# A change to a kernel

A Trainium2 kernel in Tile. Each change is traced through the code before it is run; then its result is given, and at the end why.

## The inputs

From the reference program:

~~~python
D_MODEL = 1024
BATCH = 1
SEQ = 256
DEPTH = 2
N_A_LAYERS = DEPTH // 2
N_B_LAYERS = DEPTH - N_A_LAYERS
HEAD_DIM = 64
A_HEADS = D_MODEL // (2 * HEAD_DIM)
A_VDIM = 2 * HEAD_DIM
A_QK_WIDTH = A_HEADS * 2 * HEAD_DIM
A_V_WIDTH = A_HEADS * A_VDIM
B_HEADS = D_MODEL // HEAD_DIM
B_WIDTH = B_HEADS * HEAD_DIM
FFN_HIDDEN = 256 * ((8 * D_MODEL // 3 + 255) // 256)
BLOCK_Q = 128
NUM_BUCKETS = 32
MAX_DISTANCE = 128
N_MOD = 9
EPS = 1e-6
DEPTH_2 = 1
N_MEM = 256
SC_WIDTH = D_MODEL
SC_KERNEL = 3
CF_WIDTH = D_MODEL
CF_KERNEL = 31
XA_HEADS = 4
XA_HEAD_DIM = D_MODEL // XA_HEADS
PEER_HEADS = 8
PEER_NKEYS = 128
PEER_TOPK = 16
PEER_QDIM = 256
PEER_HALF = PEER_QDIM // 2
PEER_EXPERTS = PEER_NKEYS * PEER_NKEYS
PEER_CHUNK = 128
IN_COLS = 3 * SC_WIDTH + 2 * CF_WIDTH + 2 * D_MODEL
_drawn_inputs = setup_inputs
def setup_inputs(seed=0):
    out = dict(first_inputs(seed))
    for name, value in second_inputs(seed + 1).items():
        if name != "x":
            out[name + "_2"] = value
    return out
def setup_inputs(seed=0):
    import zlib
    import numpy as np
    out = dict(_drawn_inputs(seed))
    spreads = {}
    factors = {'norm_g': 3.036,
     'a_lambda': 4.542,
     'a_subln_g': 3.97,
     'kv_ada_b': 3.365,
     'kv_norm_g': 4.913,
     'cf_b_pw1_2': 4.069,
     'cf_conv_b_2': 2.688,
     'cf_ln_g_2': 3.91,
     'cf_ln_b_2': 4.441,
     'cf_b_pw2_2': 3.095,
     'norm_xa_g_2': 8.0,
     'norm_mem_g_2': 7.204,
     'final_norm_g_2': 8.036,
     'norm_peer_g_2': 8.0,
     'peer_u_2': 2.673}
    for name, (base, spread) in spreads.items():
        noise = np.random.default_rng([zlib.crc32(name.encode()), seed]).standard_normal(out[name].shape)
        drawn = base * np.exp(spread * noise) if base else spread * noise
        out[name] = __import__('jax').numpy.asarray(drawn.astype(out[name].dtype))
    for name, factor in factors.items():
        out[name] = (out[name] * factor).astype(out[name].dtype)
    return out
~~~

## The kernel

This version passes the check below. Parts that the changes do not touch are left out, as marked.

~~~python
import math
from contextlib import ExitStack, nullcontext
import numpy as np
import concourse.bass as bass
import concourse.tile as tile
from concourse import mybir
from concourse._compat import with_exitstack
F32 = mybir.dt.float32
F32R = mybir.dt.float32r
BF16 = mybir.dt.bfloat16
U32 = mybir.dt.uint32
AF = mybir.ActivationFunctionType
ALU = mybir.AluOpType
PSUM = bass.MemoryType.PSUM
D = 1024
T = 256
KT = 8
FH = 2816
FKT = FH // 128
EPS = 1e-6
BIG = 1e30
NEG = -3.0e38
NB = 32
LAM0 = 0.8 - 0.6 * math.exp(-0.3 * 0)
VEC = {}
_n = 0
for _name, _cnt in (
    ("norm_g", 48), ("ada_b", 144), ("kv_ada_b", 16), ("kv_norm_g", 8), ("final_g", 8),
    ("norm_mix_g_2", 8), ("cf_b_pw1_2", 16), ("sc_conv_w_2", 24), ("cf_conv_w_2", 248),
    ("cf_conv_b_2", 8), ("cf_ln_g_2", 8), ("cf_ln_b_2", 8), ("cf_b_pw2_2", 8),
    ("norm_xa_g_2", 8), ("norm_mem_g_2", 8), ("norm_peer_g_2", 8), ("a_subln_g", 1),
):
    VEC[_name] = (_n, _cnt)
    _n += _cnt
NVEC = _n
def t5_bucket(rel):
    n = np.maximum(rel, 0)
    me = NB // 2
    nf = np.maximum(n, 1).astype(np.float32)
    large = me + (np.log(nf / me) / math.log(128 / me) * (NB - me)).astype(np.int32)
    return np.where(n < me, n, np.minimum(large, NB - 1))
@with_exitstack
def forward(ctx: ExitStack, tc: tile.TileContext, io, out, tap=None):
    nc = tc.nc
    pe, act, dve, pool, sync = nc.tensor, nc.scalar, nc.vector, nc.gpsimd, nc.sync
    const = ctx.enter_context(tc.tile_pool(name="const", bufs=1))
    xp = ctx.enter_context(tc.tile_pool(name="xp", bufs=1))
    hp = ctx.enter_context(tc.tile_pool(name="hp", bufs=1))
    ps = ctx.enter_context(tc.tile_pool(name="ps", bufs=4, space=PSUM))
    wkp = [None]
    BANKS = {"mm": 3, "lg": 2, "pt": 1, "po": 2}
    def bank(tag, shape):
        return ps.tile(shape, F32, tag=tag, name=tag, bufs=BANKS[tag])
    def mm_bank(shape):
        return bank("mm", shape)
    def work(tag, shape, dt=F32, bufs=2, pool_=None):
        return (pool_ or wkp[0]).tile(shape, dt, tag=tag, name=tag, bufs=bufs)
    cst = const.tile([128, 4, 128], F32, name="cst")
    vec = const.tile([128, NVEC], F32, name="vec")
    xT = xp.tile([128, KT, T], F32, name="xT")
    ones = const.tile([128, 128], F32, name="ones")
    eps_c = const.tile([128, 1], F32, name="eps_c")
    dve.memset(ones, 1.0)
    dve.memset(eps_c, EPS)
    ident, flip, tri, iota = (cst[:, i, :] for i in range(4))
    def v(name, i=0, n=1):
        c = VEC[name][0] + i
        return vec[:, c:c + n]
    class Weights:
        def __init__(self, pool_, raw_bufs, bufs):
            self.p, self.rb, self.b = pool_, raw_bufs, bufs
            self.raw = None
        def pieces(self, src, n=2048):
            raw = self.p.tile([128, 2048], F32, tag="raw", name="raw", bufs=self.rb)
            sync.dma_start(out=raw[:, :n], in_=src)
            o = 0
            while o < n:
                m = min(1024, n - o)
                yield self.split(raw[:, o:o + m], m)
                o += m
        def split(self, r, m):
            hi = self.p.tile([128, 1024], F32R, tag="whi", name="whi", bufs=self.b)
            lo = self.p.tile([128, 1024], F32R, tag="wlo", name="wlo", bufs=self.b)
            act.activation(hi[:, :m], r, AF.Copy)
            dve.tensor_tensor(lo[:, :m], r, hi[:, :m], op=ALU.subtract)
            return hi, lo
    background = []
    rate = [1.0, 0.0]
    def step(n=1):
        for _ in range(n):
            while background:
                try:
                    next(background[0])
                    break
                except StopIteration:
                    background.pop(0)
    def tick():
        rate[1] += rate[0]
        while rate[1] >= 1.0:
            rate[1] -= 1.0
            step()
    def mm3(o, a, b, start, stop):
        pe.matmul(o, a[0], b[0], start=start, stop=False)
        pe.matmul(o, a[0], b[1], start=False, stop=False)
        pe.matmul(o, a[1], b[0], start=False, stop=stop)
    def sl(pair, *idx):
        return pair[0][idx], pair[1][idx]
    def blk(piece, k, n=128):
        return piece[0][:, k * n:(k + 1) * n], piece[1][:, k * n:(k + 1) * n]
    def split_into(pair_hi, pair_lo, src, func=AF.Copy, **kw):
        act.activation(pair_hi, src, func, **kw)
        dve.tensor_tensor(pair_lo, src, pair_hi, op=ALU.subtract)
    class Stat:
        def __init__(self):
            self.ps = bank("po", [128, 2, 128])
            self.acc = None
            self.k = 0
        def add(self, ap):
            sq = work("sq", [128, T], bufs=3)
            act.activation(sq, ap, AF.Square)
            self.k += 1
            if self.k == KT:
                for t in range(2):
                    ts = slice(t * 128, t * 128 + 128)
                    pe.matmul(self.ps[:, t, :], self.acc[:, ts], ones, start=True, stop=False)
                    pe.matmul(self.ps[:, t, :], sq[:, ts], ones, start=False, stop=True)
            elif self.acc is None:
                self.acc = sq
            else:
                acc = work("sqa", [128, T], bufs=2)
                pool.tensor_tensor(acc, self.acc, sq, op=ALU.add)
                self.acc = acc
        def rstd(self):
            r = work("rstd", [128, 2], bufs=2)
            act.activation(r, self.ps[:, :, 0], AF.Sqrt, scale=1.0 / D, bias=eps_c)
            dve.reciprocal(r, r)
            return r
    def along_row(r):
        o = bank("pt", [128, T])
        for t in range(2):
            pe.matmul(o[:, t * 128:(t + 1) * 128], r[:, t:t + 1].to_broadcast([128, 128]), ident,
                      start=True, stop=True)
        return o
    def normed(src, r, a, b=None, pool_=None, tag="h"):
        p_ = pool_ or hp
        r = along_row(r)
        hi = p_.tile([128, KT, T], F32R, tag=tag + "hi", name="hi")
        lo = p_.tile([128, KT, T], F32R, tag=tag + "lo", name="lo")
        for k in range(KT):
            t = work("nt", [128, T], bufs=3)
            dve.scalar_tensor_tensor(t, src[:, k, :], a[:, k:k + 1], r, op0=ALU.mult, op1=ALU.mult)
            if b is None:
                split_into(hi[:, k, :], lo[:, k, :], t)
            else:
                act.activation(hi[:, k, :], t, AF.Identity, bias=b[:, k:k + 1])
                dve.scalar_tensor_tensor(lo[:, k, :], t, b[:, k:k + 1], hi[:, k, :],
                                         op0=ALU.add, op1=ALU.subtract)
        return hi, lo
    def fm_pair(p0, p1, h):
        o = [mm_bank([128, T]), mm_bank([128, T])]
        for k in range(KT):
            for oo, pp in zip(o, (p0, p1)):
                mm3(oo, blk(pp, k), sl(h, slice(None), k), k == 0, k == KT - 1)
        return o
    def fm_one(p, h):
        o = mm_bank([128, T])
        for k in range(KT):
            mm3(o, blk(p, k), sl(h, slice(None), k), k == 0, k == KT - 1)
        return o
    def proj_fm(W, name, h, consume, c0=0, c1=None, first=False):
        src = io[name]
        for c in range(c0, src.shape[0] if c1 is None else c1):
            it = W.pieces(src[c])
            if first and c == c0:
                for i, o in enumerate(fm_pair(next(it), next(it), h)):
                    consume(2 * c + i, o)
                tick()
                continue
            for i, p in enumerate(it):
                consume(2 * c + i, fm_one(p, h))
            tick()
    def proj_tm(W, src, h, dst):
        o = [mm_bank([128, T]), mm_bank([128, T])]
        it = W.pieces(src)
        for half in range(2):
            p = next(it)
            for kk in range(4):
                k = half * 4 + kk
                for t in range(2):
                    mm3(o[t], sl(h, slice(None), k, slice(t * 128, t * 128 + 128)),
                        blk(p, kk, 256), k == 0, k == KT - 1)
        for t in range(2):
            act.activation(dst[:, t, :], o[t], AF.Copy)
        tick()
    wsk = ExitStack()
    wp = wsk.enter_context(tc.tile_pool(name="wp", bufs=1))
    wkp[0] = wsk.enter_context(tc.tile_pool(name="wk", bufs=1))
    W = Weights(wp, 3, 4)
    xkv = wsk.enter_context(tc.tile_pool(name="xkv", bufs=1))
    xa_k = xkv.tile([128, KT, T], F32, name="xa_k")
    xa_v = xkv.tile([128, 2, D], F32, name="xa_v")
    first = ExitStack()
    adap = first.enter_context(tc.tile_pool(name="adap", bufs=1))
    msk = ExitStack()
    memp = msk.enter_context(tc.tile_pool(name="memp", bufs=1))
    memT = memp.tile([128, KT, T], F32, name="memT")
    sync.dma_start(out=memT, in_=io["memT"])
    sync.dma_start(out=vec, in_=io["vec"])
    sync.dma_start(out=cst, in_=io["cst"])
    cb = adap.tile([128, D], F32, name="cb")
    sync.dma_start(out=cb, in_=bass.AP(tensor=io["c"].tensor, offset=io["c"].offset, ap=[[0, 128], [1, D]]))
    act.activation(cb, cb, AF.Silu)
    mods = {}
    gate = [None]
    def after_gate():
        return tc.issue_after(gate[0].ins) if gate[0] is not None else nullcontext()
    def ada_part(src, chunk0, bias, name):
        acc = const.tile([128, KT], F32, name=f"acc_{name}")
        for c in range(4):
            raw = adap.tile([128, 2, D], F32, tag="araw", name="araw", bufs=2)
            sync.dma_start(out=raw, in_=src[chunk0 + c])
            for i in range(2):
                junk = adap.tile([128, D], BF16, tag="junk", name="junk", bufs=1)
                with after_gate():
                  dve.tensor_tensor_reduce(
                    out=junk, in0=raw[:, i, :], in1=cb, scale=1.0, scalar=0.0,
                    op0=ALU.mult, op1=ALU.add, accum_out=acc[:, 2 * c + i:2 * c + i + 1])
            if c < 3:
                yield
        m = const.tile([128, KT], F32, name=f"mod_{name}")
        dve.tensor_tensor(m, acc, bias, op=ALU.add)
        kind = name[-3:-1]
        if kind == "sc":
            g = v("kv_norm_g", 0, 8) if name[0] == "k" else v(
                "norm_g", (int(name[0]) * 3 + int(name[-1]) - 1) * 8, 8)
            dve.scalar_tensor_tensor(m, m, 1.0, g, op0=ALU.add, op1=ALU.mult)
        elif kind == "gt" and name[-1] != "2":
            dve.tensor_scalar(m, m, 0.5, None, op0=ALU.mult)
        mods[name] = m
        yield
    def ada_all():
        parts = [f"{k}{n}" for n in (1, 2, 3) for k in ("sh", "sc", "gt")]
        for layer in range(2):
            if layer == 1:
                for i, nm in enumerate(("k_sh1", "k_sc1")):
                    yield from ada_part(io["kv_ada"], 4 * i, v("kv_ada_b", 8 * i, 8), nm)
            for i, nm in enumerate(parts):
                yield from ada_part(io[f"ada{layer}"], 4 * i, v("ada_b", 72 * layer + 8 * i, 8),
                                    f"{layer}_{nm}")
    ada = ada_all()
    background.append(ada)
    def mod(name):
        while name not in mods:
            next(ada)
        return mods[name]
    st = Stat()
    for k in range(KT):
        st.add(memT[:, k, :])
    hm = normed(memT, st.rstd(), v("norm_mem_g_2", 0, 8))
    msk.close()
    sync.dma_start(out=xT, in_=io["xT"])
    def xa_k_evac(n, o):
        act.activation(xa_k[:, n, :], o, AF.Copy)
    proj_fm(W, "w_xk", hm, xa_k_evac, first=True)
    for c in range(4):
        proj_tm(W, io["w_xv"][c], hm, xa_v[:, :, c * 256:(c + 1) * 256])
    rate[0] = 0.73
    st = Stat()
    for k in range(KT):
        st.add(xT[:, k, :])
    last = [None]
    def residual(n, o, s, st):
        last[0] = dve.scalar_tensor_tensor(xT[:, n, :], o, s, xT[:, n, :], op0=ALU.mult, op1=ALU.add)
        st.add(xT[:, n, :])
    def ffn(f, h, gate):
        with tc.tile_pool(name="ff", bufs=1) as fp:
            ghi = fp.tile([128, FKT, T], F32R, name="ghi")
            glo = fp.tile([128, FKT, T], F32R, name="glo")
            src = io[f"ffn_in{f}"]
            for j in range(FKT):
                it = W.pieces(src[j])
                if j == 0:
                    og, ou = fm_pair(next(it), next(it), h)
                else:
                    og = fm_one(next(it), h)
                    ou = fm_one(next(it), h)
                sg = work("sil", [128, T], bufs=2)
                act.activation(sg, og, AF.Silu)
                pr = work("pr", [128, T], bufs=2)
                dve.tensor_tensor(pr, sg, ou, op=ALU.mult)
                split_into(ghi[:, j, :], glo[:, j, :], pr)
                tick()
            s = mod(gate)
            st = Stat()
            src = io[f"ffn_out{f}"]
            def stream():
                for c in range(src.shape[0]):
                    for p in W.pieces(src[c]):
                        for k in range(8):
                            yield blk(p, k)
                    tick()
            wb = stream()
            for n in range(KT):
                o = mm_bank([128, T])
                for k in range(FKT):
                    mm3(o, next(wb), (ghi[:, k, :], glo[:, k, :]), k == 0, k == FKT - 1)
                residual(n, o, s[:, n:n + 1], st)
        return st
    h = normed(xT, st.rstd(), mod("0_sc1"), mod("0_sh1"))
    st = ffn(0, h, "0_gt1")
    if tap:
        tap("x_ffn0", xT)
    rate[0] = 0.0
    with tc.tile_pool(name="aa", bufs=1) as ap_:
        h = normed(xT, st.rstd(), mod("0_sc2"), mod("0_sh2"))
        V = ap_.tile([128, 2, D], F32, name="V")
        TB = ap_.tile([128, 8, 256], F32, name="TB")
        oh = ap_.tile([32, 384], F32, tag="w", name="oh", bufs=2)
        rb = ap_.tile([32, 8], F32, name="rb")
        sync.dma_start(out=oh, in_=io["t5"])
        sync.dma_start(out=rb, in_=io["rel_bias"])
        mrow = ap_.tile([8, 384], F32, tag="wT", name="mrow", bufs=2)
        pool.memset(mrow[:, 0:256], 0.0)
        pool.memset(mrow[:, 256:384], BIG)
        pf = bank("lg", [8, 384])
        pe.matmul(pf, rb, oh, start=True, stop=True)
        gneg = ap_.tile([8, 384], F32, tag="w", name="gneg", bufs=2)
        dve.scalar_tensor_tensor(gneg, pf, -1.0, mrow, op0=ALU.mult, op1=ALU.add)
        TF = ap_.tile([128, 8, 256], F32, tag="ohi", name="TF")
        for hd in range(8):
            s_ = gneg[hd:hd + 1, :]
            sync.dma_start(out=TF[:, hd, :],
                           in_=bass.AP(tensor=s_.tensor, offset=s_.offset,
                                       ap=[list(s_.ap[0]), [1, 128], [1, 256]]))
        for q in range(4):
            pb = bank("lg", [128, 2, 256])
            pe.matmul(pb, flip, TF[:, 2 * q:2 * q + 2, :], start=True, stop=True)
            act.activation(TB[:, 2 * q:2 * q + 2, :], pb, AF.Copy)
        lamb = ap_.tile([128, 4, 64], F32, name="lamb")
        la = io["a_lambda"]
        sync.dma_start(out=lamb, in_=bass.AP(tensor=la.tensor, offset=la.offset, ap=[[0, 128], [64, 4], [1, 64]]))
        lj = ap_.tile([128, 64], F32, name="lj")
        ls = ap_.tile([128, 2], F32, name="ls")
        for i in range(2):
            dve.tensor_tensor_reduce(out=lj, in0=lamb[:, 2 * i, :], in1=lamb[:, 2 * i + 1, :], scale=1.0,
                                     scalar=0.0, op0=ALU.mult, op1=ALU.add, accum_out=ls[:, i:i + 1])
        le = ap_.tile([128, 2], F32, name="le")
        act.activation(le, ls, AF.Exp)
        nlam = ap_.tile([128, 1], F32, name="nlam")
        dve.tensor_tensor(nlam, le[:, 1:2], le[:, 0:1], op=ALU.subtract)
        dve.tensor_scalar(nlam, nlam, -LAM0, None, op0=ALU.add)
        g08 = ap_.tile([128, 1], F32, name="g08")
        dve.tensor_scalar(g08, v("a_subln_g"), 1.0 - LAM0, None, op0=ALU.mult)
        ohi = ap_.tile([128, 8, 256], F32R, tag="ohi", name="ohi")
        olo = ap_.tile([128, 8, 256], F32R, name="olo")
        qk = {}
        qz = [ap_.tile([128, 2, 256], F32, name=f"qz{i}") for i in range(4)]
# ... lines 358 to 360 left out
        def a_q(n, o):
            t = qz[n % 4]
            for m in range(2):
                rows = slice(m * 64, m * 64 + 64)
                act.activation(t[rows, m, :], o[rows, :], AF.Copy, scale=-0.125)
            qk["q", n] = t
        def a_k(n, o):
            t = ap_.tile([128, 256], F32, tag="kT", name="kT", bufs=4)
            act.activation(t, o, AF.Copy)
            qk["k", n] = t
        def a_head(hd, ss):
            qT, kT = qk.pop(("q", hd)), qk.pop(("k", hd))
            e = ap_.tile([128, 2, 384], F32, tag="e", name="e", bufs=2)
            nmx = ap_.tile([128, 4], F32, tag="nmx", name="nmx", bufs=2)
            s = ap_.tile([128, 4], F32, tag="sm", name="sm", bufs=2)
# ... lines 376 to 386 left out
            rs = ap_.tile([128, 4], F32, tag="rs", name="rs", bufs=2)
            dve.reciprocal(rs, s)
            dve.tensor_scalar(rs[:, 2:4], rs[:, 2:4], nlam, None, op0=ALU.mult)
            w = ap_.tile([128, 384], F32, tag="w", name="w", bufs=2)
# ... lines 391 to 397 left out
            wT = ap_.tile([128, 384], F32, tag="wT", name="wT", bufs=2)
# ... lines 399 to 404 left out
            o = ap_.tile([128, 2, 128], F32, tag="on", name="on", bufs=4)
# ... lines 406 to 410 left out
        def a_out(hd, o, rr):
            for t in range(2):
                c = (hd % 2) * 2 + t
                dve.tensor_scalar(o[:, t, :], o[:, t, :], rr[:, c:c + 1], None, op0=ALU.mult)
            pt = bank("po", [128, 256])
            for t in range(2):
                pe.transpose(pt[:, t * 128:(t + 1) * 128], o[:, t, :], ident)
            act.activation(ohi[:, hd, :], pt, AF.Copy, scale=g08)
            dve.scalar_tensor_tensor(olo[:, hd, :], pt, g08, ohi[:, hd, :], op0=ALU.mult, op1=ALU.subtract)
        def a_v(c):
            proj_tm(W, io["a_v"][c], h, V[:, :, c * 256:(c + 1) * 256])
        late = []
        for g in range(4):
# ... lines 424 to 429 left out
            ss = ap_.tile([128, 4], F32, tag="ss", name="ss", bufs=2)
# ... lines 431 to 435 left out
            rr = ap_.tile([128, 4], F32, tag="rr", name="rr", bufs=2)
# ... lines 437 to 442 left out
        st = Stat()
# ... lines 444 to 448 left out
    gate[0] = last[0]
    st = ffn(1, h, "0_gt3")
# ... lines 451 to 454 left out
    bp = bsk.enter_context(tc.tile_pool(name="bp", bufs=1))
    kA = bp.tile([128, 16, T], F32, name="kA")
    vB = bp.tile([128, 2, D], F32, name="vB")
    FN = bp.tile([16, T], F32, name="FN")
# ... lines 459 to 461 left out
    with tc.tile_pool(name="kvp", bufs=1) as kp:
        hk = normed(xT, r, mod("k_sc1"), mod("k_sh1"), pool_=kp, tag="k")
        fg = kp.tile([128, KT, 16], F32, name="fg")
        fgh = kp.tile([128, KT, 16], F32R, name="fgh")
        fgl = kp.tile([128, KT, 16], F32R, name="fgl")
        fb = kp.tile([16, 1], F32, name="fb")
# ... lines 468 to 470 left out
        def k_evac(n, o):
            for i in range(2):
                act.activation(kA[0:64, 2 * n + i, :], o[64 * i:64 * i + 64, :], AF.Copy)
# ... lines 474 to 477 left out
        zb = kp.tile([16, T], F32, name="zb")
        dve.tensor_scalar(zb, z, fb, None, op0=ALU.add)
        az = kp.tile([16, T], F32, name="az")
        act.activation(az, zb, AF.Abs)
        act.activation(az, az, AF.Exp, scale=-1.0)
        act.activation(az, az, AF.Ln, bias=1.0)
        dve.scalar_tensor_tensor(zb, zb, 0.0, az, op0=ALU.min, op1=ALU.subtract)
        lft = kp.tile([128, 2, 16], F32, name="lft")
# ... lines 486 to 493 left out
        FT = kp.tile([16, T], F32, name="FT")
# ... lines 495 to 502 left out
    gate[0] = kv_last[0]
    st = ffn(2, h, "1_gt1")
# ... lines 505 to 508 left out
    with tc.tile_pool(name="ba", bufs=1) as ap_:
        h = normed(xT, st.rstd(), mod("1_sc2"), mod("1_sh2"))
        ohi = ap_.tile([128, KT, 256], F32R, name="bohi")
        olo = ap_.tile([128, KT, 256], F32R, name="bolo")
        mask = ap_.tile([128, 256], F32, name="mask")
# ... lines 514 to 516 left out
        qA = ap_.tile([128, 16, T], F32, name="qA")
# ... lines 518 to 520 left out
        def b_q(n, o):
            for i in range(2):
                act.activation(qA[0:64, 2 * n + i, :], o[64 * i:64 * i + 64, :], AF.Copy, scale=-0.125)
        def b_pair(n):
            po = bank("po", [128, 2, 2, 128])
            o = ap_.tile([128, 2, 128], F32, tag="on", name="on", bufs=2)
            cols = slice(n * 128, n * 128 + 128)
            for i in range(2):
                hd = 2 * n + i
                lg = bank("lg", [128, 384])
                pe.matmul(lg[:, 0:128], qA[:, hd, 0:128], kA[:, hd, 0:128], start=True, stop=True)
                pe.matmul(lg[:, 128:384], qA[:, hd, 128:256], kA[:, hd, :], start=True, stop=True)
                e = ap_.tile([128, 384], F32, tag="e", name="e", bufs=3)
                nmx = ap_.tile([128, 2], F32, tag="nmx", name="nmx", bufs=3)
                s_ = ap_.tile([128, 2], F32, tag="sm", name="sm", bufs=3)
                for t, (a, b) in enumerate(((0, 128), (128, 384))):
                    dve.tensor_tensor_reduce(
                        out=e[:, a:b], in0=lg[:, a:b], in1=mask[:, 128 - a if t == 0 else 0:256], scale=1.0, scalar=BIG,
                        op0=ALU.add, op1=ALU.min, accum_out=nmx[:, t:t + 1])
                    act.activation(e[:, a:b], e[:, a:b], AF.Exp, scale=-1.0, bias=nmx[:, t:t + 1],
                                   accum_out=s_[:, t:t + 1])
                dve.reciprocal(s_, s_)
                pt = bank("pt", [128, 384])
                for j in range(3):
                    pe.transpose(pt[:, j * 128:(j + 1) * 128], e[:, j * 128:(j + 1) * 128], ident)
                wT = ap_.tile([128, 384], F32, tag="wT", name="wT", bufs=2)
                act.activation(wT, pt, AF.Copy)
                pe.matmul(po[:, i, 0, :], wT[:, 0:128], vB[:, 0, cols], start=True, stop=True)
                pe.matmul(po[:, i, 1, :], wT[:, 128:256], vB[:, 0, cols], start=True, stop=False)
                pe.matmul(po[:, i, 1, :], wT[:, 256:384], vB[:, 1, cols], start=False, stop=True)
                d = slice(i * 64, i * 64 + 64)
                for t in range(2):
                    dve.tensor_scalar(o[:, t, d], po[:, i, t, d], s_[:, t:t + 1], None, op0=ALU.mult)
            pt = bank("po", [128, 256])
            for t in range(2):
                pe.transpose(pt[:, t * 128:(t + 1) * 128], o[:, t, :], ident)
            act.activation(ohi[:, n, :], pt, AF.Copy)
            dve.tensor_tensor(olo[:, n, :], pt, ohi[:, n, :], op=ALU.subtract)
        for g in range(4):
            proj_fm(W, "b_w_q", h, b_q, g, g + 1, first=(g == 0))
            b_pair(2 * g)
            b_pair(2 * g + 1)
        s = mod("1_gt2")
        st = Stat()
        proj_fm(W, "b_w_o", (ohi, olo), lambda n, o: residual(n, o, s[:, n:n + 1], st))
    bsk.close()
    if tap:
        tap("x_attn1", xT)
    h = normed(xT, st.rstd(), mod("1_sc3"), mod("1_sh3"))
    rate[0] = 0.5
    gate[0] = last[0]
    st = ffn(3, h, "1_gt3")
    rate[0] = 1.0
    first.close()
    background.clear()
    r = along_row(st.rstd())
    st = Stat()
    for k in range(KT):
        dve.scalar_tensor_tensor(xT[:, k, :], xT[:, k, :], v("final_g", k), r, op0=ALU.mult, op1=ALU.mult)
        st.add(xT[:, k, :])
    if tap:
        tap("x_first", xT)
    def residual2(n, o, st):
        dve.tensor_tensor(xT[:, n, :], o, xT[:, n, :], op=ALU.add)
        st.add(xT[:, n, :])
    h = normed(xT, st.rstd(), v("norm_mix_g_2", 0, 8))
    with tc.tile_pool(name="cv", bufs=1) as cp:
        cf = cp.tile([128, KT, 288], F32, name="cf")
        cfc = cp.tile([128, KT, T], F32, name="cfc")
        scx = cp.tile([128, KT, 258], F32, name="scx")
        gsc = cp.tile([128, KT, T], F32, name="gsc")
        gcf = cp.tile([128, KT, T], F32, name="gcf")
# ... lines 593 to 595 left out
        def conv_cf():
            for i in range(KT):
                while i >= ready[0]:
                    yield
                dve.tensor_scalar(cfc[:, i, :], cf[:, i, 0:T], v("cf_conv_w_2", i * 31), v("cf_conv_b_2", i),
                                  op0=ALU.mult, op1=ALU.add)
                for j in range(1, 31):
                    dve.scalar_tensor_tensor(cfc[:, i, :], cf[:, i, j:j + T], v("cf_conv_w_2", i * 31 + j),
                                             cfc[:, i, :], op0=ALU.mult, op1=ALU.add)
                    yield
        held = {}
        def cf_evac(n, o):
            i = n // 2
            if n % 2 == 0:
                held["a"] = o
                return
            sg = work("sil", [128, T], bufs=2)
            act.activation(sg, o, AF.Sigmoid, bias=v("cf_b_pw1_2", 8 + i))
            dve.scalar_tensor_tensor(cf[:, i, 30:30 + T], held["a"], v("cf_b_pw1_2", i), sg,
                                     op0=ALU.add, op1=ALU.mult)
            ready[0] = i + 1
            step(4)
        def scx_evac(n, o):
            i = n // 2
            if n % 2 == 0:
                t = work("pr", [128, T], bufs=2)
                act.activation(t, o, AF.Copy)
                held["c"] = t
                return
            dve.tensor_tensor(scx[:, i, 2:2 + T], held["c"], o, op=ALU.mult)
            step(6)
        yhi = cp.tile([128, KT, T], F32R, tag="phi", name="yhi", bufs=2)
        ylo = cp.tile([128, KT, T], F32R, tag="plo", name="ylo", bufs=2)
        def scb_evac(i, o):
            t = cp.tile([128, T], F32, tag="sct", name="sct", bufs=2)
            dve.tensor_scalar(t, scx[:, i, 0:T], v("sc_conv_w_2", i * 3), None, op0=ALU.mult)
            for j in (1, 2):
                dve.scalar_tensor_tensor(t, scx[:, i, j:j + T], v("sc_conv_w_2", i * 3 + j), t,
                                         op0=ALU.mult, op1=ALU.add)
            dve.tensor_tensor(t, t, o, op=ALU.mult)
            split_into(yhi[:, i, :], ylo[:, i, :], t)
            step(4)
        def gate_evac(n, o):
            act.activation((gsc if n < 8 else gcf)[:, n % 8, :], o, AF.Sigmoid)
            step(4)
        conv = conv_cf()
        background.append(conv)
        proj_fm(W, "w_cf", h, cf_evac, first=True)
        proj_fm(W, "w_scx", h, scx_evac)
        proj_fm(W, "w_scb", h, scb_evac)
        proj_fm(W, "w_gate", h, gate_evac)
        def sc_out(n, o):
            dve.tensor_tensor(gsc[:, n, :], gsc[:, n, :], o, op=ALU.mult)
            step(4)
        proj_fm(W, "sc_w_out", (yhi, ylo), sc_out)
        for _ in conv:
            pass
        background.clear()
        pm = bank("po", [128, T])
        for i in range(KT):
            pe.matmul(pm, ones, cfc[:, i, :], start=(i == 0), stop=(i == KT - 1))
        mu = cp.tile([128, T], F32, name="mu")
        act.activation(mu, pm, AF.Copy, scale=1.0 / D)
        st = Stat()
        for i in range(KT):
            dve.tensor_tensor(cfc[:, i, :], cfc[:, i, :], mu, op=ALU.subtract)
            st.add(cfc[:, i, :])
        r = along_row(st.rstd())
        chi = cp.tile([128, KT, T], F32R, tag="phi", name="chi", bufs=2)
        clo = cp.tile([128, KT, T], F32R, tag="plo", name="clo", bufs=2)
        for i in range(KT):
            t = work("nt", [128, T], bufs=3)
            dve.tensor_tensor(t, cfc[:, i, :], r, op=ALU.mult)
            act.activation(cfc[:, i, :], t, AF.Silu, scale=v("cf_ln_g_2", i), bias=v("cf_ln_b_2", i))
            split_into(chi[:, i, :], clo[:, i, :], cfc[:, i, :])
        mhi = cp.tile([128, KT, T], F32R, tag="phi", name="mhi", bufs=2)
        mlo = cp.tile([128, KT, T], F32R, tag="plo", name="mlo", bufs=2)
        def pw2(n, o):
            dve.scalar_tensor_tensor(gcf[:, n, :], o, v("cf_b_pw2_2", n), gcf[:, n, :], op0=ALU.add, op1=ALU.mult)
            dve.tensor_tensor(gcf[:, n, :], gcf[:, n, :], gsc[:, n, :], op=ALU.add)
            split_into(mhi[:, n, :], mlo[:, n, :], gcf[:, n, :])
        proj_fm(W, "cf_w_pw2", (chi, clo), pw2, first=True)
        st = Stat()
        proj_fm(W, "w_mix_out", (mhi, mlo), lambda n, o: residual2(n, o, st), first=True)
    if tap:
        tap("x_conv", xT)
    h = normed(xT, st.rstd(), v("norm_xa_g_2", 0, 8))
    with tc.tile_pool(name="xa", bufs=1) as ap_:
        ohi = ap_.tile([128, KT, 256], F32R, name="xohi")
        olo = ap_.tile([128, KT, 256], F32R, name="xolo")
        qs = {}
        def x_q(n, o):
            t = ap_.tile([128, 256], F32, tag="qT", name="qT", bufs=4)
            act.activation(t, o, AF.Copy, scale=1.0 / 16)
            qs[n] = t
        def x_head(hd):
            lg = bank("lg", [128, 2, T])
            for t in range(2):
                for d in range(2):
                    pe.matmul(lg[:, t, :], qs[2 * hd + d][:, t * 128:(t + 1) * 128], xa_k[:, 2 * hd + d, :],
                              start=(d == 0), stop=(d == 1))
            nmx = ap_.tile([128, 2], F32, tag="nmx", name="nmx", bufs=2)
            dve.tensor_reduce(nmx, lg, axis=mybir.AxisListType.X, op=ALU.max, negate=True)
            e = ap_.tile([128, 2, T], F32, tag="e", name="e", bufs=2)
            s_ = ap_.tile([128, 2], F32, tag="sm", name="sm", bufs=2)
            for t in range(2):
                act.activation(e[:, t, :], lg[:, t, :], AF.Exp, bias=nmx[:, t:t + 1], accum_out=s_[:, t:t + 1])
            dve.reciprocal(s_, s_)
            for t in range(2):
                dve.tensor_scalar(e[:, t, :], e[:, t, :], s_[:, t:t + 1], None, op0=ALU.mult)
            pt = bank("pt", [128, 2, T])
            for m in range(2):
                for t in range(2):
                    pe.transpose(pt[:, m, t * 128:(t + 1) * 128], e[:, t, m * 128:(m + 1) * 128], ident)
            wT = ap_.tile([128, 2, T], F32, tag="wT", name="wT", bufs=2)
# ... lines 711 to 721 left out
        st = Stat()
# ... lines 723 to 727 left out
    NI = 128
    MID = 64
    with tc.tile_pool(name="pw", bufs=1) as pw, tc.tile_pool(name="pe0", bufs=1) as p0:
        W = Weights(pw, 2, 3)
        S0 = p0.tile([128, MID, T], F32, name="S0")
        sel3 = p0.tile([128, 3, T], F32, name="sel3")
        def experts_u(e0, e1, evac):
            for c in range(e0 // 2, e1 // 2):
                for i, p in enumerate(W.pieces(io["peer_u"][c])):
                    evac(2 * c + i, fm_one(p, h))
        with tc.tile_pool(name="tk", bufs=1) as tk:
            sk = tk.tile([128, 2, 128], F32, name="sk")
            sync.dma_start(out=sk, in_=io["subkeys"])
            SC = tk.tile([128, 2, 16, 128], F32, name="SC")
            tops = tk.tile([128, 2, 16, 16], F32, name="tops")
            topi = tk.tile([128, 2, 16, 16], U32, name="topi")
            todo = []
            def q_evac(n, o):
                q = tk.tile([128, T], F32, tag="pq", name="pq", bufs=2)
                act.activation(q, o, AF.Copy)
                pss = bank("lg", [128, 2, 128])
                for t in range(2):
                    pe.matmul(pss[:, t, :], q[:, t * 128:(t + 1) * 128], sk[:, n % 2, :], start=True, stop=True)
                act.activation(SC[:, :, n, :], pss, AF.Copy)
                todo.append(n)
                step(4)
            def top16(src, val, idx):
                dve.max(out=val[:, 0:8], in_=src)
                dve.max_index(out=idx[:, 0:8], in_max=val[:, 0:8], in_values=src)
                dve.match_replace(out=src, in_to_replace=val[:, 0:8], in_values=src, imm_value=NEG)
                dve.max(out=val[:, 8:16], in_=src)
                dve.max_index(out=idx[:, 8:16], in_max=val[:, 8:16], in_values=src)
            def topk():
# ... lines 761 to 767 left out
                for t in range(2):
                    tv = tops[:, t].rearrange("p (h w) k -> p h w k", w=2)
                    ca = tk.tile([128, 8, 112], F32, tag="ca", name="ca", bufs=1)
# ... lines 771 to 777 left out
                    fs = tk.tile([128, 8, 16], F32, tag="fs", name="fs", bufs=1)
                    fi = tk.tile([128, 8, 16], U32, tag="fi", name="fi", bufs=1)
# ... lines 780 to 782 left out
                    topf = tk.tile([128, 16, 16], F32, tag="topf", name="topf", bufs=1)
                    dve.tensor_copy(topf, topi[:, t])
                    bits = tk.tile([128, 4, 8, 16], U32, tag="bits", name="bits", bufs=1)
# ... lines 786 to 788 left out
                    ab = tk.tile([128, 2, 8, 16], F32, tag="ab", name="ab", bufs=1)
# ... lines 790 to 794 left out
                    res = tk.tile([128, 3, 128], F32, tag="res", name="res", bufs=1)
                    tf = topf.rearrange("p (h w) k -> p h w k", w=2)
                    for which in range(2):
                        eq = tk.tile([128, 8, 16, 16], F32, tag="eq", name="eq", bufs=1)
# ... lines 799 to 809 left out
                    gs = tk.tile([128, 8], F32, tag="gs", name="gs", bufs=1)
# ... lines 811 to 822 left out
            def evac0(i, o):
                act.activation(S0[:, i, :], o, AF.Gelu)
                step(2)
# ... lines 826 to 831 left out
        with tc.tile_pool(name="pe1", bufs=1) as p1:
            wkp[0] = p1
            S1 = p1.tile([128, NI - MID, T], F32, name="S1")
            def group(g, m):
                pg = bank("lg", [128, 4, 128])
                for j in range(4):
                    t = 4 * g + j
                    A = p1.tile([128, 128], F32, tag="va", name="ohA", bufs=4)
                    B = p1.tile([128, 128], F32, tag="vb", name="ohB", bufs=4)
# ... lines 841 to 857 left out
            def evac1(i, o):
                tau = 4 * done[0]
                k = i - MID
                if tau < T:
                    act.activation(S1[:, k, tau:], o[:, tau:], AF.Gelu)
                if tau > 0:
                    t = work("sil", [128, T], bufs=1)
                    act.activation(t[:, :tau], o[:, :tau], AF.Gelu)
                    dve.tensor_tensor(S1[:, k, :tau], S1[:, k, :tau], t[:, :tau], op=ALU.mult)
                if done[0] < 64:
                    group(done[0], i + 1)
                    done[0] += 1
# ... lines 870 to 874 left out
            for c in range(NI // 2):
                for i, p in enumerate(W.pieces(io["peer_v"][c])):
                    e = 2 * c + i
                    a = S0[:, e, :] if e < MID else S1[:, e - MID, :]
                    for t in range(2):
                        ph = p1.tile([128, 128], F32R, tag="va", name="vph", bufs=4)
                        pl = p1.tile([128, 128], F32R, tag="vb", name="vpl", bufs=4)
# ... lines 882 to 886 left out
            fin = W.p.tile([128, 2048], F32, tag="raw", name="fin", bufs=2)[:, :D]
            fg_ = io["final_norm_g_2"]
            sync.dma_start(out=fin, in_=bass.AP(tensor=fg_.tensor, offset=fg_.offset, ap=[[0, 128], [1, D]]))
            ss = p1.tile([128, 2], F32, name="fss")
            for t in range(2):
                y = W.p.tile([128, D], F32, tag=("whi", "wlo")[t], name="y", bufs=3)
# ... lines 893 to 898 left out
                jk = W.p.tile([128, 2048], F32, tag="raw", name="jk", bufs=2)
# ... lines 900 to 904 left out
def _cols(a):
    a = np.asarray(a)
    return np.ascontiguousarray(a.reshape(-1, 128).T)
def _fm(w):
    n = w.shape[1]
    a = w.reshape(8, 128, n // 256, 2, 128).transpose(2, 1, 3, 0, 4)
    return np.ascontiguousarray(a).reshape(n // 256, 128, 2048)
def _tm(w):
    n = w.shape[1]
    a = w.reshape(8, 128, n // 256, 256).transpose(2, 1, 0, 3)
    return np.ascontiguousarray(a).reshape(n // 256, 128, 2048)
def _pairs(a, b):
    k, n = a.shape
    w = np.stack([a.reshape(k, n // 128, 128), b.reshape(k, n // 128, 128)], axis=2)
    return w.reshape(k, 2 * n)
def _ffn_out(w):
    a = w.reshape(FKT, 128, 8, 128).transpose(2, 0, 1, 3).reshape(8 * FKT // 16, 16, 128, 128)
    return np.ascontiguousarray(a.transpose(0, 2, 1, 3)).reshape(8 * FKT // 16, 128, 2048)
def _ada(w):
    n = w.shape[1]
    return np.ascontiguousarray(w.reshape(D, n // 256, 2, 128).transpose(1, 3, 2, 0))
# ... lines 926 to 978 left out
def program(arrays):
    import concourse.bacc as bacc
    nc = bacc.Bacc("TRN2", target_bir_lowering=False, num_devices=1)
    io = {n: nc.dram_tensor(n, a.shape, mybir.dt.from_np(a.dtype), kind="ExternalInput").ap()
          for n, a in arrays.items()}
    out = nc.dram_tensor("out", (T, D), F32, kind="ExternalOutput").ap()
    with tile.TileContext(nc) as tc:
        forward(tc, io, out)
    return nc
def kernel(**inputs):
    from concourse.bass_utils import run_bass_kernel_spmd
    arrays = layout(inputs)
    nc = program(arrays)
    r = run_bass_kernel_spmd(nc, [arrays], core_ids=[0])
    return r.results[0]["out"].reshape(1, T, D)
~~~

## The check

Each version is built for the chip and then run in the instruction-level simulator with its race detector on. The run must end, and the outputs must be finite and agree with the reference within bounds. A version can fail by a data race, a semaphore race, a deadlock, NaN or inf, wrong values, a read of memory that it has not written, or a refusal by the build. The simulator fills memory that was never written with NaN and refuses most reads of bytes that still belong to an earlier tile. Tile gives a tile its slot at its first write; tiles of one tag take their slots in the order in which the code first writes them, while other ready work may be reordered; a deadlock over slots is found when the kernel is built. The race detector takes semaphore waits and drains, with what follows from them, as order. Queue order serves between TensorE's matmuls and transposes, except in the row-tile case below; on another engine it does not order a compute instruction's write after an earlier compute instruction's read, whatever the distance. It also counts as data races, when nothing orders them, two engines on one PSUM bank and 32-partition quadrant, reads included; two matmuls from different row tiles of one tiling mode into one bank and quadrant; and two Pool instructions in which different Q7 cores both read or both write the same 16 partitions, the cores being counted from each operand's start partition. A wait on an engine's compute instruction covers its earlier compute instructions. Most reads of SBUF or PSUM bytes last written under another tensor's name are refused, padding included.

## Change 1, to the kernel above

~~~diff
--- before.py
+++ after.py
@@ -70,13 +70,13 @@
         def __init__(self, pool_, raw_bufs, bufs):
             self.p, self.rb, self.b = pool_, raw_bufs, bufs
             self.raw = None
-        def pieces(self, src, n=2048):
+        def pieces(self, src, n=2048, whole=()):
             raw = self.p.tile([128, 2048], F32, tag="raw", name="raw", bufs=self.rb)
             sync.dma_start(out=raw[:, :n], in_=src)
             o = 0
             while o < n:
                 m = min(1024, n - o)
-                yield self.split(raw[:, o:o + m], m)
+                yield (raw[:, o:o + m],) if o // 1024 in whole else self.split(raw[:, o:o + m], m)
                 o += m
         def split(self, r, m):
             hi = self.p.tile([128, 1024], F32R, tag="whi", name="whi", bufs=self.b)
@@ -111,15 +111,21 @@
         act.activation(pair_hi, src, func, **kw)
         dve.tensor_tensor(pair_lo, src, pair_hi, op=ALU.subtract)
     class Stat:
-        def __init__(self):
+        def __init__(self, on_pe=False):
             self.ps = bank("po", [128, 2, 128])
             self.acc = None
             self.k = 0
-        def add(self, ap):
+            self.on_pe = on_pe
+            if on_pe:
+                self.ps2 = bank("lg", [128, 2, 128])
+        def add(self, ap, scale=1.0):
             sq = work("sq", [128, T], bufs=3)
-            act.activation(sq, ap, AF.Square)
+            act.activation(sq, ap, AF.Square, scale=scale)
             self.k += 1
-            if self.k == KT:
+            if self.on_pe:
+                pe.matmul(self.ps[:, 0, :], sq[:, 0:128], ones, start=(self.k == 1), stop=(self.k == KT))
+                pe.matmul(self.ps2[:, 0, :], sq[:, 128:256], ones, start=(self.k == 1), stop=(self.k == KT))
+            elif self.k == KT:
                 for t in range(2):
                     ts = slice(t * 128, t * 128 + 128)
                     pe.matmul(self.ps[:, t, :], self.acc[:, ts], ones, start=True, stop=False)
@@ -131,8 +137,19 @@
                 pool.tensor_tensor(acc, self.acc, sq, op=ALU.add)
                 self.acc = acc
         def rstd(self):
-            r = work("rstd", [128, 2], bufs=2)
-            act.activation(r, self.ps[:, :, 0], AF.Sqrt, scale=1.0 / D, bias=eps_c)
+            r = work("rstd", [128, 2], bufs=3)
+            if self.on_pe:
+                act.activation(r[:, 0:1], self.ps[:, 0, 0:1], AF.Sqrt, scale=1.0 / D, bias=eps_c)
+                act.activation(r[:, 1:2], self.ps2[:, 0, 0:1], AF.Sqrt, scale=1.0 / D, bias=eps_c)
+            else:
+                act.activation(r, self.ps[:, :, 0], AF.Sqrt, scale=1.0 / D, bias=eps_c)
+            dve.reciprocal(r, r)
+            return r
+        def rstd_after(self, r1):
+            r = work("rstd", [128, 2], bufs=3)
+            dve.tensor_tensor(r, r1, r1, op=ALU.mult)
+            dve.tensor_tensor(r, self.ps[:, :, 0], r, op=ALU.mult)
+            act.activation(r, r, AF.Sqrt, scale=1.0 / D, bias=eps_c)
             dve.reciprocal(r, r)
             return r
     def along_row(r):
@@ -141,13 +158,13 @@
             pe.matmul(o[:, t * 128:(t + 1) * 128], r[:, t:t + 1].to_broadcast([128, 128]), ident,
                       start=True, stop=True)
         return o
-    def normed(src, r, a, b=None, pool_=None, tag="h"):
+    def normed(src, r, a, b=None, pool_=None, tag="h", keep=None):
         p_ = pool_ or hp
         r = along_row(r)
         hi = p_.tile([128, KT, T], F32R, tag=tag + "hi", name="hi")
         lo = p_.tile([128, KT, T], F32R, tag=tag + "lo", name="lo")
         for k in range(KT):
-            t = work("nt", [128, T], bufs=3)
+            t = work("nt", [128, T], bufs=3) if keep is None else keep[:, k, :]
             dve.scalar_tensor_tensor(t, src[:, k, :], a[:, k:k + 1], r, op0=ALU.mult, op1=ALU.mult)
             if b is None:
                 split_into(hi[:, k, :], lo[:, k, :], t)
@@ -162,24 +179,27 @@
             for oo, pp in zip(o, (p0, p1)):
                 mm3(oo, blk(pp, k), sl(h, slice(None), k), k == 0, k == KT - 1)
         return o
-    def fm_one(p, h):
+    def fm_one(p, h, h32=None):
         o = mm_bank([128, T])
         for k in range(KT):
+            if len(p) == 1:
+                pe.matmul(o, p[0][:, k * 128:(k + 1) * 128], h32[:, k, :], start=(k == 0), stop=(k == KT - 1))
+                continue
             mm3(o, blk(p, k), sl(h, slice(None), k), k == 0, k == KT - 1)
         return o
-    def proj_fm(W, name, h, consume, c0=0, c1=None, first=False):
+    def proj_fm(W, name, h, consume, c0=0, c1=None, first=False, whole=(), h32=None):
         src = io[name]
         for c in range(c0, src.shape[0] if c1 is None else c1):
-            it = W.pieces(src[c])
+            it = W.pieces(src[c], whole=whole if not (first and c == c0) else ())
             if first and c == c0:
                 for i, o in enumerate(fm_pair(next(it), next(it), h)):
                     consume(2 * c + i, o)
                 tick()
                 continue
             for i, p in enumerate(it):
-                consume(2 * c + i, fm_one(p, h))
+                consume(2 * c + i, fm_one(p, h, h32))
             tick()
-    def proj_tm(W, src, h, dst):
+    def proj_tm(W, src, h, dst, scale=None):
         o = [mm_bank([128, T]), mm_bank([128, T])]
         it = W.pieces(src)
         for half in range(2):
@@ -190,7 +210,7 @@
                     mm3(o[t], sl(h, slice(None), k, slice(t * 128, t * 128 + 128)),
                         blk(p, kk, 256), k == 0, k == KT - 1)
         for t in range(2):
-            act.activation(dst[:, t, :], o[t], AF.Copy)
+            act.activation(dst[:, t, :], o[t], AF.Copy, scale=1.0 if scale is None else scale[:, t:t + 1])
         tick()
     wsk = ExitStack()
     wp = wsk.enter_context(tc.tile_pool(name="wp", bufs=1))
@@ -204,8 +224,10 @@
     msk = ExitStack()
     memp = msk.enter_context(tc.tile_pool(name="memp", bufs=1))
     memT = memp.tile([128, KT, T], F32, name="memT")
-    sync.dma_start(out=memT, in_=io["memT"])
-    sync.dma_start(out=vec, in_=io["vec"])
+    for k in (0, 4):
+        sync.dma_start(out=memT[:, k:k + 4, :], in_=io["memT"][:, k:k + 4, :])
+        if k == 0:
+            sync.dma_start(out=vec, in_=io["vec"])
     sync.dma_start(out=cst, in_=io["cst"])
     cb = adap.tile([128, D], F32, name="cb")
     sync.dma_start(out=cb, in_=bass.AP(tensor=io["c"].tensor, offset=io["c"].offset, ap=[[0, 128], [1, D]]))
@@ -253,17 +275,25 @@
         while name not in mods:
             next(ada)
         return mods[name]
+    gm_ = v("norm_mem_g_2", 0, 8)
+    hm = (hp.tile([128, KT, T], F32R, tag="hhi", name="hi"), hp.tile([128, KT, T], F32R, tag="hlo", name="lo"))
+    for k in range(KT):
+        act.activation(hm[0][:, k, :], memT[:, k, :], AF.Copy, scale=gm_[:, k:k + 1])
+        dve.scalar_tensor_tensor(hm[1][:, k, :], memT[:, k, :], gm_[:, k:k + 1], hm[0][:, k, :],
+                                 op0=ALU.mult, op1=ALU.subtract)
     st = Stat()
     for k in range(KT):
         st.add(memT[:, k, :])
-    hm = normed(memT, st.rstd(), v("norm_mem_g_2", 0, 8))
+    rm = st.rstd()
+    rm_row = memp.tile([128, T], F32, name="rm_row")
+    act.activation(rm_row, along_row(rm), AF.Copy)
+    def xa_k_evac(n, o):
+        dve.tensor_tensor(xa_k[:, n, :], o, rm_row, op=ALU.mult)
+    proj_fm(W, "w_xk", hm, xa_k_evac, first=True)
+    sync.dma_start(out=xT, in_=io["xT"])
+    for c in range(4):
+        proj_tm(W, io["w_xv"][c], hm, xa_v[:, :, c * 256:(c + 1) * 256], scale=rm)
     msk.close()
-    sync.dma_start(out=xT, in_=io["xT"])
-    def xa_k_evac(n, o):
-        act.activation(xa_k[:, n, :], o, AF.Copy)
-    proj_fm(W, "w_xk", hm, xa_k_evac, first=True)
-    for c in range(4):
-        proj_tm(W, io["w_xv"][c], hm, xa_v[:, :, c * 256:(c + 1) * 256])
     rate[0] = 0.73
     st = Stat()
     for k in range(KT):
@@ -272,7 +302,7 @@
     def residual(n, o, s, st):
         last[0] = dve.scalar_tensor_tensor(xT[:, n, :], o, s, xT[:, n, :], op0=ALU.mult, op1=ALU.add)
         st.add(xT[:, n, :])
-    def ffn(f, h, gate):
+    def ffn(f, h, gate, more=None):
         with tc.tile_pool(name="ff", bufs=1) as fp:
             ghi = fp.tile([128, FKT, T], F32R, name="ghi")
             glo = fp.tile([128, FKT, T], F32R, name="glo")
@@ -305,6 +335,8 @@
                 for k in range(FKT):
                     mm3(o, next(wb), (ghi[:, k, :], glo[:, k, :]), k == 0, k == FKT - 1)
                 residual(n, o, s[:, n:n + 1], st)
+                if more is not None:
+                    more.add(xT[:, n, :], scale=v("final_g", n))
         return st
     h = normed(xT, st.rstd(), mod("0_sc1"), mod("0_sh1"))
     st = ffn(0, h, "0_gt1")
@@ -569,22 +601,22 @@
     h = normed(xT, st.rstd(), mod("1_sc3"), mod("1_sh3"))
     rate[0] = 0.5
     gate[0] = last[0]
-    st = ffn(3, h, "1_gt3")
+    st2 = Stat()
+    st = ffn(3, h, "1_gt3", more=st2)
     rate[0] = 1.0
     first.close()
     background.clear()
-    r = along_row(st.rstd())
-    st = Stat()
-    for k in range(KT):
-        dve.scalar_tensor_tensor(xT[:, k, :], xT[:, k, :], v("final_g", k), r, op0=ALU.mult, op1=ALU.mult)
-        st.add(xT[:, k, :])
-    if tap:
-        tap("x_first", xT)
+    r1 = st.rstd()
+    r12 = st2.rstd_after(r1)
+    dve.tensor_tensor(r12, r12, r1, op=ALU.mult)
+    gfm = const.tile([128, KT], F32, name="gfm")
+    dve.tensor_tensor(gfm, v("final_g", 0, 8), v("norm_mix_g_2", 0, 8), op=ALU.mult)
     def residual2(n, o, st):
         dve.tensor_tensor(xT[:, n, :], o, xT[:, n, :], op=ALU.add)
         st.add(xT[:, n, :])
-    h = normed(xT, st.rstd(), v("norm_mix_g_2", 0, 8))
     with tc.tile_pool(name="cv", bufs=1) as cp:
+        h32 = cp.tile([128, KT, T], F32, name="h32")
+        h = normed(xT, r12, gfm, keep=h32)
         cf = cp.tile([128, KT, 288], F32, name="cf")
         cfc = cp.tile([128, KT, T], F32, name="cfc")
         scx = cp.tile([128, KT, 258], F32, name="scx")
@@ -641,9 +673,14 @@
         conv = conv_cf()
         background.append(conv)
         proj_fm(W, "w_cf", h, cf_evac, first=True)
-        proj_fm(W, "w_scx", h, scx_evac)
-        proj_fm(W, "w_scb", h, scb_evac)
-        proj_fm(W, "w_gate", h, gate_evac)
+        row = along_row(r1)
+        for k in range(KT):
+            dve.scalar_tensor_tensor(xT[:, k, :], xT[:, k, :], v("final_g", k), row, op0=ALU.mult, op1=ALU.mult)
+        if tap:
+            tap("x_first", xT)
+        proj_fm(W, "w_scx", h, scx_evac, whole=(1,), h32=h32)
+        proj_fm(W, "w_scb", h, scb_evac, whole=(1,), h32=h32)
+        proj_fm(W, "w_gate", h, gate_evac, whole=(1,), h32=h32)
         def sc_out(n, o):
             dve.tensor_tensor(gsc[:, n, :], gsc[:, n, :], o, op=ALU.mult)
             step(4)
@@ -656,7 +693,7 @@
             pe.matmul(pm, ones, cfc[:, i, :], start=(i == 0), stop=(i == KT - 1))
         mu = cp.tile([128, T], F32, name="mu")
         act.activation(mu, pm, AF.Copy, scale=1.0 / D)
-        st = Stat()
+        st = Stat(on_pe=True)
         for i in range(KT):
             dve.tensor_tensor(cfc[:, i, :], cfc[:, i, :], mu, op=ALU.subtract)
             st.add(cfc[:, i, :])
~~~

### Trace

1. Diff in order.
 - `pieces`: `whole` yields a one-element tuple of `raw` in place of a split pair.
 - `Stat`: `on_pe` adds an `lg` bank `ps2` and per-add matmuls; `add` gains `scale`.
 - `rstd`: tag `rstd` goes to bufs=3; new `rstd_after`.
 - `normed`: `keep` replaces tag `nt`.
 - `fm_one`, `proj_fm`: one F32 matmul per k for whole pieces, moving operand `h32`.
 - `proj_tm`: a per-partition `scale`.
 - The `memT` load comes in two halves with `vec` between.
 - Memory norm: `hm` without rstd, `rm` and `rm_row` applied in the evacuations, `xT` load and `msk.close()` later.
 - `ffn`: `more.add` after each residual; `st2 = Stat()` for ffn 3.
 - First-model end: `r12`, `gfm`, `h32` in pool `cv`, in-place scaling of `xT` moved after `w_cf`.
 - Conv norm: `Stat(on_pe=True)`.

2. Whole pieces. For n=2048, `o // 1024` is 0 then 1, so `whole=(1,)` splits piece 0 and passes raw[:, 1024:2048]. `len(p) == 1` picks the F32 matmul: stationary `p[0][:, k*128:(k+1)*128]` for k=0..7, moving `h32[:, k, :]` of 256 columns, start at 0 and stop at 7. Both operands are F32 in SBUF, and the output is 1 KiB of one bank. The last `raw` reader is now a matmul on its second half; raw has 3 slots and the matmul waits on its own data. For first chunks `whole` becomes (), and `fm_pair` sees pairs. Closed.

3. Memory norm. Is `vec` written before `gm_` is read? `sync.dma_start(out=vec, ...)` comes earlier in the code, and Tile makes the read wait for it. The hi tile is Copy(memT*g) and lo is memT*g minus hi. In the transposed layout the token factor is common to a column, so `o * rm_row` is right for `xa_k`; in `proj_tm` tokens are partitions and `rm[:, t:t+1]` is the right factor. `xa_k_evac` has one PSUM input and one SBUF input, which VectorE may take. `rm_row` is a `memp` tile read only in `w_xk`; the pool closes after `w_xv`. `rm` remains until the fourth `proj_tm`, with no later `rstd` before it. For `a_v` scale is None and becomes 1.0. These agree with the old values.

4. `rstd_after`. `st2` sums (g·x)² through `scale=v("final_g", n)`, a [128,1] operand. Multiplying by r1², dividing by D and adding EPS inside the square root gives the second norm's rstd of x·r1·g. Then r12·r1 with `gfm` gives the same h. The multiply `self.ps[:, :, 0] * r` has one PSUM operand. Three `rstd` slots hold r1 and r12 with one spare. The in-place scaling of `xT` follows the `normed` reads in code, so Tile orders it. Values hold.

5. PSUM for two Stats in ffn 3. Each Stat writes its `po` bank only at k == 8. At n=7 `st` writes first, then `st2`; `po` has 2 slots, and the earlier Stat's bank was read by `normed` before ffn 3. `along_row` uses `pt`. The banks fit.

6. SBUF slots for two Stats in ffn 3. The question is whether `sq` (bufs=3) and `sqa` carry two interleaved running sums. The line between the hunks is unaltered: `acc = work("sqa", [128, T], bufs=2)`. Both Stats use it in the same `wk` pool. By hand, code order st then st2:
 - n=0: st writes sq#1 and keeps it as acc; st2 writes sq#2 and keeps it. `sq` has one slot free.
 - n=1: st writes sq#3 in the last slot, then sqa#1 = sq#1 + sq#3, freeing both sq tiles. st2 writes sq#4, then sqa#2 = sq#2 + sq#4, freeing both. `sq` is well. `sqa` slots: sqa#1 (st's acc) and sqa#2 (st2's acc), both occupied.
 - n=2: st writes sq#5, then `pool.tensor_tensor(acc, self.acc, sq)` as sqa#3 = sqa#1 + sq#5. The first write of sqa#3 needs a slot.

7. Can a slot come free for sqa#3? sqa#1 is read by this very instruction, so its release depends on the instruction that asks for the slot. sqa#2 is next read by st2's add at n=2, which writes sqa#4; that is later in the tag's order and itself needs a slot. If sqa#4 went first, it would face the same two occupied slots. Nothing else reads either tile. With a single Stat, two slots sufficed: sqa#1 and sqa#2 alternated, the old one freed once the new was written. Two sums need 2 live plus 1 being written, that is 3. The cycle is closed, and it rests on printed lines only. The schedule cannot avoid it: `more` is always `st2` in this call, and each Stat goes through the `sqa` branch for k = 2 to 7.

8. Earlier failures: space in `cv`. cf 9216, cfc 8192, scx 8256, gsc and gcf 16384, phi and plo 32768, sct 2048, h32 8192: 85056 bytes. Outside: wp 57344, hp 16384, xkv 16384, xT 8192, wk about 12400, const about 7100. The total is near 203000 against about 212992 (208 KiB usable, as the Trainium skill's SBUF page gives), so over 5 KiB of room. `adap` is closed by then.

9. Conv Stat. `ps` and `ps2` are in different banks, so the two groups open at once do not clear each other's written bits, which the Trainium skill's PSUM page says a second start in one bank and quadrant would do. Each has start at k=1 and stop at k=8, and the two Sqrt reads take [128,1] each. The `lg` tag is idle there, and of the two `po` slots `pm` holds one. This closes.

10. Weighing. The arithmetic, banks and space of the change hold. The running sums of ffn 3 need a third `sqa` slot at n=2 and there are two, with each holder waiting behind the write that wants the slot. That is certain on every schedule and is found while building, before any value is computed. Forecast: a deadlock over the slots of tag `sqa`.

Verdict before the run: it deadlocks (chance of passing: 3 in 100).

### Result

The version deadlocked.

~~~text
DeadlockException: Deadlock detected!
Tile sqa_12711 (needed by I-12712, InstTensorTensor from kernel.py::137) is waiting for a slot of tag 'sqa' (without tag= or offset=, a tile's tag is its name) of pool 'wk' (bufs=2); all of that tag's slots are held by sqa_12619, sqa_12623.
Tile sq_12799 (needed by I-12800, InstActivation from kernel.py::123) is waiting for a slot of tag 'sq' (without tag= or offset=, a tile's tag is its name) of pool 'wk' (bufs=3); all of that tag's slots are held by sq_12709, sq_12713, sq_12795.
Tile whi_13359 (needed by I-13361, InstActivation from kernel.py::84) is waiting for a slot of tag 'whi' (without tag= or offset=, a tile's tag is its name) of pool 'wp' (bufs=4); all of that tag's slots are held by whi_13222, whi_13226, whi_13291, whi_13320.
Tile raw_13561 (needed by I-13562, InstDMACopy from kernel.py::75) is waiting for a slot of tag 'raw' (without tag= or offset=, a tile's tag is its name) of pool 'wp' (bufs=3); all of that tag's slots are held by raw_13357, raw_13425, raw_13493.
If the tiles on a line above must be live at the same time, raise bufs= for their tag or give some of them another tag.
  line 1028, in kernel: nc = program(arrays)
  line 1022, in program: with tile.TileContext(nc) as tc:
~~~

## Trying a fix

Steps 6 and 7 found this fault: sqa_12711, the output of I-12712 at line 137, is their sqa#3, and sqa_12619 and sqa_12623 are sqa#1 and sqa#2. The waits on `sq`, `whi` and `raw` are backed up behind it. Tag `sqa` needs a third slot.

~~~diff
--- before.py
+++ after.py
@@ -134,5 +134,5 @@
                 self.acc = sq
             else:
-                acc = work("sqa", [128, T], bufs=2)
+                acc = work("sqa", [128, T], bufs=3)
                 pool.tensor_tensor(acc, self.acc, sq, op=ALU.add)
                 self.acc = acc
~~~

With three `sqa` slots, each Stat writes its new sum in the spare slot and frees its old one before the other Stat adds; three `sq` slots then suffice. Pool `wk` grows by 1024 bytes per partition. Pools `bp` and `ba` with `adap` open come to about 209700 of about 212800 by the printed tiles, `cv` to about 204000. Left-out lines and a numeric fault hidden by the deadlock remain the risks. Chance of passing: 88 in 100.

The patched version passed the check.

The run confirms that the third `sqa` slot is enough and that the check finds no second fault behind the deadlock; the patched version was not run on a chip. The space totals in the forecast rest on the printed tiles, and the pass shows only that everything fits. The patch cures the fault and adds no ordering. It gives up 1024 bytes per partition of `wk` and no part of the change.

## Why change 1 failed

The deciding rule, from the message and the code, is that the live tiles of a tag plus the one being written must fit in `bufs`. Two running sums need 2 + 1 = 3. In the earlier kernel one `Stat` at a time accumulated, so 1 + 1 = 2 sufficed, and that alone protected these lines.

On a chip. The build stops while the instructions are being ordered, so no program exists and nothing reaches a chip.

The trace in hindsight. Step 6 decided it with the slot count at n=2, and step 7 closed the cycle. Step 8 is false in "8192: 85056 bytes": the listed terms do give 85056, but `mu`, 1024 bytes, is left out, so the pool needs at least 86080. Its "const about 7100" is not borne out either: the printed tiles of that pool, `gfm` included, come to 6184 bytes before padding. The two errors nearly cancel, so the total near 203000 stands, and the near 10000 bytes of room hold the third `sqa` slot.

To carry over. When a change makes two accumulators run interleaved, count for each tag they share the live tiles of both plus the one being written, and compare that with `bufs`.
